# A change to a kernel

A Trainium2 kernel in Tile. Each change is traced through the code before it is run; then its result is given, and at the end why.

## The inputs

From the reference program:

~~~python
D_MODEL = 1024
BATCH = 1
SEQ = 2048
DEPTH = 1
HEAD_DIM = 64
A_HEADS = 6
A_WIDTH = A_HEADS * HEAD_DIM
DILATED_PATTERNS = ((128, 1), (512, 4), (2048, 16))
B_HEADS = 6
B_NOPE = 64
B_ROPE = 32
B_VDIM = 64
Q_RANK = 192
KV_RANK = 128
B_WIDTH = B_HEADS * B_VDIM
ROPE_THETA = 10000.0
QBLOCK = 128
C_GROUPS = 4
C_GROUP_DIM = 64
C_WIDTH = C_GROUPS * C_GROUP_DIM
CHUNK = 128
MIX_WIDTH = A_WIDTH + B_WIDTH + C_WIDTH
D_FF = 4 * D_MODEL
ALPHA = (2 * DEPTH) ** 0.25
BETA = (8 * DEPTH) ** -0.25
EPS = 1e-5
NEG_INF = -1e30
OFF_CQ = 3 * A_WIDTH
OFF_CKV = OFF_CQ + Q_RANK
OFF_KPE = OFF_CKV + KV_RANK
OFF_U = OFF_KPE + B_ROPE
OFF_V = OFF_U + C_WIDTH
P_IN = OFF_V + C_WIDTH
kernel_name = 'hybrid_dilated_mla_sgu_deepnorm_encoder'
_first_inputs = setup_inputs
_narrow_inputs = setup_inputs
~~~

The reference program's inputs, by name, type and shape:

~~~text
x: float32 [1, 2048, 1024]
w_in: float32 [1, 1024, 2016]
q_norm: float32 [1, 192]
w_q_up: float32 [1, 192, 576]
kv_norm: float32 [1, 128]
w_kv_up: float32 [1, 128, 768]
sgu_ln_g: float32 [1, 256]
sgu_ln_b: float32 [1, 256]
sgu_w: float32 [1, 4, 128, 128]
sgu_b: float32 [1, 4, 128]
mix_norm: float32 [1, 1024]
w_out: float32 [1, 1024, 1024]
ln1_g: float32 [1, 1024]
ln1_b: float32 [1, 1024]
w_ff1: float32 [1, 1024, 4096]
b_ff1: float32 [1, 4096]
w_ff2: float32 [1, 4096, 1024]
b_ff2: float32 [1, 1024]
ln2_g: float32 [1, 1024]
ln2_b: float32 [1, 1024]
~~~

## The kernel

This version passes the check below. Parts that the changes do not touch are left out, as marked.

~~~python
import math
import contextlib
from contextlib import ExitStack
import numpy as np
import concourse.bass as bass
import concourse.tile as tile
from concourse import mybir
from concourse._compat import with_exitstack
from concourse.masks import make_identity
F32 = mybir.dt.float32
F32R = mybir.dt.float32r
BF16 = mybir.dt.bfloat16
AF = mybir.ActivationFunctionType
ALU = mybir.AluOpType
AX = mybir.AxisListType
PSUM = bass.MemoryType.PSUM
DRAM = bass.MemoryType.DRAM
S = 2048
DM = 1024
DFF = 4096
P = 128
NH = 6
HD = 64
EPS = 1e-5
ALPHA = 2.0 ** 0.25
TB = 512
NB = S // TB
NT = S // P
KD = DM // P
SLOPES = [float(np.float32(2.0 ** (-8.0 * (i + 1) / NH))) for i in range(NH)]
DILS = (1, 4, 16)
BIG = 1e30
OFFX = 60
RB = 3
ME = 3
LLAG = 4
LATE_ROWS = 2
U_STEP = 1
U_LAST = 2
N_LAST = 3
M_STEP = 2
XR = 4
W_CUT = (0, 256, 512, 1024)
G_GAP = 5
G_STEP = 3
X_BUFS = 9
RATE_P = 2.1
RATE_D = 0.75
RATE_O = 2.8
D_WAIT = 14
D_LAG = 2
D_GAP = 0
D_PREP = 0
D_MAX = 3
D_MRATE = 2.2
MP = 4
ON_POOL = "qks"
ALAG = 0
HP_L = 0
HP_PG = 50
HP_PW = 0
HP_PE = 0
HP_LS = 20
HP_LE = 0
HP_LP = 0
HP_LM = 50
HP_LA = 0
HP_LV = 0
HP_LF = 0
HP_LQ = 100
HP_LK = 100
HP_DM = -100
HP_DR = 0
HP_DS = 0
HP_DT = 0
HP_DE = 0
HP_DV = 100
HP_DC = 0
M0_LAG = 3
HP = dict(L=HP_L, PG=HP_PG, PW=HP_PW, PE=HP_PE, LS=HP_LS, LE=HP_LE, LP=HP_LP, LM=HP_LM, LA=HP_LA, LV=HP_LV, LF=HP_LF, LQ=HP_LQ, LK=HP_LK, DM=HP_DM, DR=HP_DR, DS=HP_DS, DT=HP_DT, DE=HP_DE, DV=HP_DV, DC=HP_DC)
MS_C = None
MS_M = None
MS_F = None
QB = 3
SSB = "av"
PTB = ("av", "st")
PT_AV = 1920
X_EARLY = 5
Q_TO = 18
def f(ap):
    return ap.bitcast(F32)
@with_exitstack
def hybrid_layer(ctx: ExitStack, tc: tile.TileContext, a):
    nc = tc.nc
    act, dve, pool, pe, sp = nc.scalar, nc.vector, nc.gpsimd, nc.tensor, nc.sync
    def sbuf(es, name, side="left", bufs=1):
        return es.enter_context(tc.tile_pool(name=name, bufs=bufs, side=side, reuse_waits="tile"))
    cpool = sbuf(ctx, "const")
    sm = sbuf(ctx, "small", bufs=2)
    dpool = ctx.enter_context(tc.tile_pool(name="scratch", bufs=1, space=DRAM))
    ppool = ctx.enter_context(tc.tile_pool(name="psum", bufs=1, space=PSUM))
    BANKS = dict(st=3, mx=3, av=1, ac=1)
    def bank(kind, nm, shape=(P, TB)):
        return ppool.tile(list(shape), F32, tag=kind, name=nm, bufs=BANKS[kind])
    ident = cpool.tile([P, P], F32, name="ident")
    make_identity(nc, ident)
    ones = cpool.tile([P, 2], F32, name="ones")
    pool.memset(ones, 1.0)
    mhalf = cpool.tile([P, 16], F32, name="mhalf")
    pool.memset(mhalf, -0.5)
    dt_ = lambda shape, nm: dpool.tile(shape, F32, name=nm)
# ... lines 112 to 121 left out
    x1T_d = [dt_([P, KD, S // 2], f"x1T_d{i}") for i in range(2)]
    xb_d = [dt_([TB, DM], f"xb_d{i}") for i in range(NB)]
    xx_d = [dt_([P, 14, TB], f"xx_d{i}") for i in range(KD // 2)]
    vv_d = [[dt_([P, 14, TB], f"vv_d{c}{i}") for i in range(2)] for c in range(DFF // TB)]
    hid_d = [[dt_([P, 4, TB], f"hid_d{i}_{j}") for j in range(NB)] for i in range(8)]
    def hp(k):
        return tc.high_priority(HP[k]) if HP.get(k) else contextlib.nullcontext()
    def dma(out, in_):
        sp.dma_start(f(out) if out.dtype == F32R else out, f(in_) if in_.dtype == F32R else in_)
    def put(out, in_):
        act.dma_start(f(out) if out.dtype == F32R else out, f(in_) if in_.dtype == F32R else in_)
    def mm3(ps, wh, wl, xh, xl, first, last, reopen=False):
        pe.matmul(ps, wh, xh, start=first, stop=False, skip_group_check=reopen)
        pe.matmul(ps, wl, xh, start=False, stop=False, skip_group_check=reopen)
        pe.matmul(ps, wh, xl, start=False, stop=last, skip_group_check=reopen)
    def rstd(sp_pool, out, var, n, scale, tag):
        t = sp_pool.tile([P, 16], F32, tag=tag, name=tag)
        dve.tensor_scalar(t[:, :n], var, scale, EPS, ALU.mult, ALU.add)
        pool.tensor_tensor(out, t[:, :n], mhalf[:, :n], op=ALU.pow)
    def bcast(ap, n=P):
        return ap.to_broadcast([n, ap.shape[-1]])
    def spread(ps, cols):
        for j in range(cols.shape[-1]):
            pe.transpose(ps[:, j * P:(j + 1) * P], cols[:, j:j + 1].to_broadcast([P, P]), ident)
    def load_x(pl, b, eng, bufs, raw, nr, wait=()):
        xs = []
        for k in range(KD):
            if k < len(wait):
                wait[k]()
            xr = raw.tile([P, TB], F32, tag="xr", name=f"xr{b}_{k}", bufs=nr)
            dma(xr, a["xT"][:, k, b * TB:(b + 1) * TB])
            xh = pl.tile([P, TB], F32R, tag="xh", name=f"xh{b}_{k}", bufs=bufs)
            xl = pl.tile([P, TB], F32R, tag="xl", name=f"xl{b}_{k}", bufs=bufs)
# ... lines 155 to 158 left out
    def load_wf(pl, nm, src, tag, bufs, w=1024, two=False, raw=None):
        wr = (raw or pl).tile([P, 1024], F32, tag="wfr", name=f"wfr{nm}", bufs=2)
        if two:
            dma(wr[0:64, :w], src)
            dma(wr[64:128, :w], src)
        else:
            dma(wr[:, :w], src)
        wh = pl.tile([P, w], F32R, tag=f"{tag}h", name=f"{tag}h{nm}", bufs=bufs)
        wl = pl.tile([P, w], F32R, tag=f"{tag}l", name=f"{tag}l{nm}", bufs=bufs)
        act.copy(wh, wr[:, :w])
        dve.tensor_tensor(wl, wr[:, :w], f(wh), op=ALU.subtract)
        return wh, wl
    def latent_columns(xp):
        with ExitStack() as es:
# ... lines 173 to 176 left out
            def acc_bank(nm):
                count[0] += 1
                return bank(("st", "mx")[count[0] % 2], nm)
            gains = up.tile([P, 3], F32, name="gains")
            rr = {}
            def columns(b, xs, ws):
                craw = op.tile([P, 3, TB], F32, tag="craw", name=f"craw{b}")
                ssq = bank("av", f"ssq{b}", (P, 2, 4))
                sq = []
                for i in range(3):
# ... lines 187 to 191 left out
                    q = op.tile([P, TB], F32, tag="sq", name=f"sq{i}_{b}", bufs=3)
# ... lines 193 to 199 left out
                r = op.tile([P, 2, 4], F32, tag="rr", name=f"rr{b}")
# ... lines 201 to 204 left out
            def norm(b, craw):
                cn = [op.tile([P, 3, TB], F32R, tag=f"cn{x}", name=f"cn{x}{b}", bufs=1) for x in "hl"]
                for g, tiles in ((0, (0, 1)), (1, (2,))):
                    rb = acc_bank(f"rb{b}{g}")
                    spread(rb, rr[b][:, g])
                    for i in tiles:
                        h = cn[0][:, i]
                        cr = craw[:, i]
                        if i == 1:
                            cr = op.tile([P, TB], F32, tag="c1", name=f"c1{b}")
# ... lines 215 to 223 left out
            def spill(src, dst, nm):
                st = op.tile([P, TB], F32, tag="st", name=f"sp{nm}", bufs=4)
                act.copy(st, src)
                put(dst, st)
            def rotate(pe_, sw, rows, tb, dst, nm, cs):
                t1 = op.tile([P, TB], F32, tag="st", name=f"rt1{nm}", bufs=4)
                t2 = op.tile([P, TB], F32, tag="st", name=f"rt2{nm}", bufs=4)
                dve.tensor_tensor(t1[:rows], pe_, cs[0][:rows], op=ALU.mult)
                dve.tensor_tensor(t2[:rows], sw, cs[1][:rows], op=ALU.mult)
                dve.tensor_tensor(t1[:rows], t1[:rows], t2[:rows], op=ALU.add)
                dma(dst[0:rows, tb], t1[:rows])
            def up_project(b, craw, cn, ws):
                w0, w1, w2 = ws
                tb = slice(b * TB, (b + 1) * TB)
                cs = [op.tile([P, TB], F32, tag=f"tb{x}", name=f"tb{x}{b}") for x in "cs"]
                for x in range(2):
                    dma(cs[x], a["cs"][x][:, tb])
                kr = op.tile([P, TB], F32, tag="st", name=f"kr{b}", bufs=4)
                dve.tensor_copy(kr[0:32], craw[64:96, 1])
                ks = op.tile([P, TB], F32, tag="st", name=f"ks{b}", bufs=4)
# ... lines 244 to 267 left out
                for t in range(4):
# ... lines 269 to 271 left out
                    st = op.tile([P, TB], F32, tag="st", name=f"spv{b}_{t}", bufs=4)
# ... lines 273 to 275 left out
            def gating_columns(b, xs, t):
                tk = slice(t * P, (t + 1) * P)
                ps = acc_bank(f"psg{t}_{b}")
                for k in range(KD):
                    wh, wl = wg[k // 2]
                    kc = slice((k % 2) * 512, (k % 2) * 512 + 512)
                    mm3(ps, xs[k][0][:, tk], xs[k][1][:, tk], wh[:, kc], wl[:, kc], k == 0, k == KD - 1)
                    if k % 4 == 3:
                        yield
                u = op.tile([P, 512], F32, tag="gu", name=f"gu{t}_{b}")
                act.activation(u, ps, AF.Gelu_apprx_tanh)
                put(uv_d[b][:, t], u)
            raw = wp.tile([P, 1024], F32, tag="wfr", name="wfrc0", bufs=2)
            ws = [tuple(wp.tile([P, 1024], F32R, tag=f"wc{x}", name=f"wc{x}c0", bufs=7) for x in "hl")]
            def piece(i, j):
                dma(raw[:, i:j], a["wf"][0][:, i:j])
                act.copy(ws[0][0][:, i:j], raw[:, i:j])
                dve.tensor_tensor(ws[0][1][:, i:j], raw[:, i:j], f(ws[0][0][:, i:j]), op=ALU.subtract)
            first = [lambda i=i, j=j: piece(i, j) for i, j in zip(W_CUT, W_CUT[1:])]
            craw, uw, wg, work = {}, None, [], []
            def step(n=1):
                for _ in range(n):
                    if work and next(work[0], 1) == 1:
                        work.pop(0)
# ... lines 300 to 326 left out
    def projection(es, xp, xs):
        with es:
# ... lines 329 to 331 left out
            wsh = up.tile([P, 4, P], F32R, name="wsh")
            wsl = up.tile([P, 4, P], F32R, name="wsl")
            lng = up.tile([P, 256], F32, name="lng")
            lnb = up.tile([P, 256], F32, name="lnb")
            bs = up.tile([P, 4], F32, name="bs")
            def consts():
                dma(lng, bcast(a["sgu_g"]))
                dma(lnb, bcast(a["sgu_lb"]))
                dma(bs, a["sgu_bT"])
                wsr = op.tile([P, 4, P], F32, tag="st", name="wsr")
                dma(wsr, a["sguT"])
                act.copy(wsh, wsr)
                pool.tensor_tensor(wsl, wsr, f(wsh), op=ALU.subtract)
            def gate(b, UV):
                U, V = UV[:, :, 0:256], UV[:, :, 256:512]
                mv = op.tile([P, 4, 2], F32, tag="mv", name=f"mv{b}")
                for j in range(4):
                    bst = op.tile([P, 6], F32, tag="bst", name=f"bst{b}_{j}")
# ... lines 350 to 352 left out
                rv = op.tile([P, 4], F32, tag="rv", name=f"rv{b}")
                rstd(op, rv, mv[:, :, 1], 4, 1.0, "rst")
                vh = up.tile([P, 4, 256], F32R, tag="vh", name=f"vh{b}")
# ... lines 356 to 360 left out
                for q in range(2):
                    vl = up.tile([P, 4, P], F32R, tag="vl", name=f"vl{b}_{q}")
# ... lines 363 to 372 left out
                sc = op.tile([P, 4], F32, tag="sc", name=f"sc{b}")
                for j in range(4):
                    jk = op.tile([P, 256], F32, tag="jk", name=f"jk{b}_{j}", bufs=1)
                    act.activation(jk, U[:, j], AF.Square, accum_out=sc[:, j:j + 1])
                rc = op.tile([P, 4], F32, tag="rc", name=f"rc{b}")
# ... lines 378 to 382 left out
                for ft in range(2):
# ... lines 384 to 386 left out
                    st = op.tile([P, TB], F32, tag="st", name=f"sty{b}_{ft}")
# ... lines 388 to 390 left out
            def gates():
                for b in range(NB):
                    UV = up.tile([P, 4, 512], F32, tag="UV", name=f"UV{b}")
                    dma(UV, uv_d[b])
                    for _ in range(G_GAP):
                        yield
                    yield from gate(b, UV)
            def load_w(nm, src):
                w = src.shape[-1]
                wr = wp.tile([P, 768], F32, tag="wr", name=f"wr{nm}")
                dma(wr[:, :w], src)
                h = wp.tile([P, 768], F32R, tag="wh", name=f"wh{nm}", bufs=4)
                l = wp.tile([P, 768], F32R, tag="wl", name=f"wl{nm}", bufs=4)
                with hp("PW"):
                    act.copy(h[:, :w], wr[:, :w])
                    dve.tensor_tensor(l[:, :w], wr[:, :w], f(h[:, :w]), op=ALU.subtract)
                return h, l
            side = [gates()]
            def step_side():
                while side:
                    with hp("PG"):
                        if next(side[0], 1) == 1:
                            side.pop(0)
                        else:
                            return
            for b in (NB - 1, *range(NB - 1)):
# ... lines 417 to 419 left out
                for i in range(6):
# ... lines 421 to 433 left out
                    sh = op.tile([P, TB], F32R, tag="sh", name=f"sh{i}_{b}")
                    sl = op.tile([P, TB], F32R, tag="sl", name=f"sl{i}_{b}")
# ... lines 436 to 442 left out
                for t in range(4):
# ... lines 444 to 452 left out
                    va = op.tile([P, TB], F32, tag="st", name=f"va{b}_{t}")[:, :384]
# ... lines 454 to 459 left out
    def latent(done):
        SC = 96.0 ** -0.5
        LAG = LLAG
# ... lines 463 to 469 left out
        K = [[sets[i].tile([97, S], F32R, name=f"K{x}{i}") for x in "HL"] for i in range(2)]
        VV = {}
        vraw = {}
        def split_k(t, rows, raw, c):
            with hp("LK"):
                act.copy(t[0][rows, c], raw[rows])
                (pool if "k" in ON_POOL else dve).tensor_tensor(t[1][rows, c], raw[rows], f(t[0][rows, c]), op=ALU.subtract)
        def load_k(h, b):
            tb = slice(b * TB, (b + 1) * TB)
            raw = qp.tile([96, TB], F32, tag="raw", name=f"kr{h}_{b}", bufs=2)
            dma(raw[0:64], kn_d[h // 2][(h % 2) * 64:(h % 2) * 64 + 64, tb])
            rows = slice(0, 64)
            if h < 2:
                dma(raw[64:96], kp_d[:, tb])
                rows = slice(0, 96)
                if b == 0:
                    pool.memset(f(K[h][0][96:97]), 1.0)
            return lambda: split_k(K[h % 2], rows, raw, tb)
        def load_v(h, c):
            if c == 0:
                VV[h] = sets[h % 2].tile([P, NT, P], F32R, tag="VV", name=f"VV{h}")
            raw = qp.tile([P, 8, 64], F32, tag="vraw", name=f"vraw{h}_{c}", bufs=1)
            t = slice(8 * c, 8 * c + 8)
            dma(raw, vb_d[h // 2][:, t, (h % 2) * 64:(h % 2) * 64 + 64])
            def split():
                act.copy(VV[h][:, t, 0:64], raw)
                pool.tensor_tensor(VV[h][:, t, 64:128], raw, f(VV[h][:, t, 0:64]), op=ALU.subtract)
            return split
        def load_q(h, b):
            tb = slice(b * TB, (b + 1) * TB)
            s = dict(h=h, b=b)
            raw = qp.tile([96, TB], F32, tag="raw", name=f"qr{h}_{b}", bufs=2)
            dma(raw[0:64], qn_d[h // 2][(h % 2) * 64:(h % 2) * 64 + 64, tb])
            dma(raw[64:96], qp_d[h // 4][(h % 4) * 32:(h % 4) * 32 + 32, tb])
            for x in "HL":
                s["Q" + x] = qp.tile([97, TB], F32R, tag=f"Q{x}", name=f"Q{x}{h}_{b}")
            def split():
                with hp("LQ"):
                    act.copy(s["QH"][0:96], raw)
                    (pool if "q" in ON_POOL else dve).tensor_tensor(s["QL"][0:96], raw, f(s["QH"][0:96]), op=ALU.subtract)
            s["split"] = split
            s["m16"] = qp.tile([P, 4, 4], F32, tag="m16", name=f"m16{h}_{b}")
            s["c"] = 0
            return s
        def max_to(s, lim):
            kh = K[s["h"] % 2][0]
            while s["c"] < lim:
# ... lines 517 to 523 left out
                if c == 15:
                    m4 = qp.tile([P, 4], F32, tag="m4", name=f"m4{s['h']}_{s['b']}")
# ... lines 526 to 530 left out
        def score(s, kt):
# ... lines 532 to 540 left out
            pr = ep.tile([P, TB], F32, tag="pr", name=f"pr{nm}", bufs=MP)
            ph = ep.tile([P, TB], F32R, tag="ph", name=f"ph{nm}")
            pl = ep.tile([P, TB], F32R, tag="pl", name=f"pl{nm}")
# ... lines 544 to 553 left out
        def add_up(s, kt, pr):
            if kt == 0:
                s["pr"] = pr
                return
            old = s["pr"] if kt == 1 else s["ac"]
            if kt == 1:
                s["ac"] = bank("ac", f"acp{s['h']}_{s['b']}")
            if kt == NT - 1:
                s["ac"] = fp.tile([P, TB], F32, tag="ac", name=f"ac{s['h']}_{s['b']}", bufs=2)
            with hp("LA"):
                dve.tensor_tensor(s["ac"], old, pr, op=ALU.add)
        def value(s, kt, ph, pl):
            h, b = s["h"], s["b"]
            if kt == 0:
                s["av"] = bank("av", f"av{h}_{b}")
            with hp("LV"):
                pe.matmul(s["av"], VV[h][:, kt], ph, start=(kt == 0), stop=False)
                pe.matmul(s["av"], VV[h][:, kt], pl, start=False, stop=(kt == NT - 1))
            if kt == NT - 1:
                while sums and sums[0][0] is s:
                    add_up(*sums.pop(0))
                finish(s)
        due = []
        def finish(s):
            h, b = s["h"], s["b"]
            nm = f"{h}_{b}"
            y = fp.tile([64, TB], F32, tag="y", name=f"y{nm}", bufs=2)
# ... lines 581 to 583 left out
            rc = fp.tile([P, 4], F32, tag="rc", name=f"rc{nm}")
            def den():
                dn = bank("mx", f"dn{nm}", (P, 4))
                for j in range(4):
                    pe.matmul(dn[:, j:j + 1], s["ac"][:, j * P:(j + 1) * P], ones[:, 0:1], start=True, stop=True)
                dve.reciprocal(rc, dn)
            def store():
                rb = bank("mx", f"rb{nm}")
                spread(rb, rc)
                dve.tensor_tensor(y, y, rb[0:64], op=ALU.mult)
                r0 = (h % 2) * 64
                dma(y_d[3 + h // 2][b][r0:r0 + 64], y)
                done.add((h, b))
            due.append([2, den])
            due.append([4, store])
        def tick():
            for e in due:
                e[0] -= 1
            while due and due[0][0] <= 0:
                due.pop(0)[1]()
# ... lines 604 to 666 left out
    def dilated():
# ... lines 668 to 671 left out
        dp = es.enter_context(tc.tile_pool(name="ad", bufs=2, space=DRAM))
        D = fp.tile([P, 256], F32, name="D")
        dma(D, a["dist"])
        KB = fp.tile([65, S], F32R, name="KB")
        pool.memset(f(KB[64:65]), 1.0)
        def prep(h):
# ... lines 678 to 680 left out
            QA = qp.tile([P, S], F32R, tag="QA", name=f"QA{h}")
            QB = qp.tile([65, S], F32R, tag="QB", name=f"QB{h}")
            KA = qp.tile([P, S], F32R, tag="KA", name=f"KA{h}")
            s.update(QA=QA, QB=QB, KA=KA, KB=KB, V=[], bias=[])
            def load(c):
                cs_ = slice(c * 1024, (c + 1) * 1024)
                dma(QA[0:64, cs_], qa_d[hp][0][rows, cs_])
                dma(KA[0:64, cs_], ka_d[hp][0][rows, cs_])
                dma(QA[64:128, cs_], qa_d[hp][0][rows, cs_])
                dma(KA[64:128, cs_], ka_d[hp][1][rows, cs_])
                dma(QB[0:64, cs_], qa_d[hp][1][rows, cs_])
            s["parts"] = [lambda: load(0), lambda: load(1)]
            def rest():
                for p, d in enumerate(DILS):
                    bt = qp.tile([P, 256], F32, tag=f"bias{p}", name=f"bias{h}_{p}")
                    act.activation(bt, D, AF.Copy, scale=-8.0 * SLOPES[h] * d)
                    s["bias"].append(bt)
            s["parts"].insert(0, rest)
            def values(p):
                d = DILS[p]
                v = qp.tile([P, d, NT // d, 66], F32, tag=f"v{p}", name=f"v{h}_{p}", bufs=1)
                src = va_d[:, h * HD:(h + 1) * HD].rearrange("(n p r) c -> p r n c", r=d, p=P)
                pool.memset(v[:, :, :, 64:65], 1.0)
                for r in range(d if d == 4 else 1):
                    if d == 16:
                        dma(v[:, :, 0, 0:64], src[:, :, 0])
                    else:
                        dma(v[:, r, :, 0:64], src[:, r])
                s["V"].append(v.rearrange("p r n c -> p (r n) c")[:, :, 0:65])
            s["values"] = values
            s["mc"] = [qp.tile([P, 16], F32, tag=f"mc{p}", name=f"mc{h}_{p}") for p in range(3)]
            s["u"] = 0
            return s
        def tok(ap, d, r, i0, n):
            if d == 1:
                return ap[:, i0:i0 + n]
            return ap[:, r + i0 * d:r + (i0 + n - 1) * d + 1:d]
        def wide(p, tl, j):
            r, n, w0, w, o = tl[j]
            pitch = TB // len(tl)
            if p == 2:
                return 0, P, (j * pitch, j * pitch + (2 * P if j < len(tl) - 1 else P))
            return min(w0, S // DILS[p] - 256), 256, (j * pitch, j * pitch + 256)
        def cols(ap, p, tl, j):
            r, n, w0, w, o = tl[j]
            m0, m, (c0, c1) = wide(p, tl, j)
            if p == 2 and c1 - c0 > P:
                return ap.rearrange("p (i r) -> p r i", r=16)[:, r:r + 2, :]
            return tok(ap, DILS[p], r, m0, m)
        def bank_cols(ps, p, tl, j):
            m0, m, (c0, c1) = wide(p, tl, j)
            out = ps[:, c0:c1]
            return out.rearrange("p (r i) -> p r i", i=P) if p == 2 and c1 - c0 > P else out
        def at(p, tl, j):
            return wide(p, tl, j)[2][0] + tl[j][2] - wide(p, tl, j)[0]
        def tiles(p):
            d = DILS[p]
            L = S // d
            out = []
            for r in range(d):
                for n in range(L // P):
                    w0, w1 = max(0, n * P - 64), min(L, n * P + 192)
                    out.append((r, n, w0, w1 - w0, w0 - (n * P - 64)))
            return out
# ... lines 745 to 750 left out
        NU = len(units)
        NU0 = sum(u[0] == 0 for u in units)
        def max_to(s, lim):
            while s["u"] < lim:
# ... lines 755 to 758 left out
                with hp("DM"):
# ... lines 760 to 762 left out
                    for j, (r, n, w0, w, o) in enumerate(tl):
                        col = {0: n, 1: n * 4 + r, 2: r}[p]
                        jk = ep.tile([P, 256], BF16, tag="jk", name=f"jk{s['h']}_{u}_{j}", bufs=1)
# ... lines 766 to 772 left out
        def first_max(s):
            h = s["h"]
            md = s["md"] = dp.tile([3, S], F32, tag="md", name=f"md{h}")
            ps = bank("mx", f"amt{h}")
            mt = qp.tile([16, P], F32, tag="mt", name=f"amt{h}s", bufs=1)
            pe.transpose(ps[0:16, 0:P], s["mc"][0], ident)
            act.copy(mt, ps[0:16, 0:P])
            dma(md[0:1].rearrange("o (n p) -> (o n) p", p=P), mt)
        def max_done(s):
# ... lines 782 to 784 left out
            m3 = qp.tile([P, 3, 16], F32, tag="m3", name=f"m3{h}")
            dma(m3, md.rearrange("t (p r) -> p t r", p=P))
            mm = qp.tile([P, 16], F32R, tag="mm", name=f"mm{h}")
            def row():
                with hp("DR"):
                    dve.tensor_reduce(mm, m3.rearrange("p t r -> p r t"), AX.X, ALU.max, negate=True)
                    mr = dp.tile([1, S], F32, tag="mr", name=f"amr{h}")
                    dma(mr.rearrange("o (p r) -> (o p) r", p=P), f(mm))
                    dma(f(s["QB"][64:65, :]), mr)
            due.append([2, row])
        due = []
        def tick():
            for e in due:
                e[0] -= 1
            while due and due[0][0] <= 0:
                due.pop(0)[1]()
# ... lines 801 to 819 left out
        first, last = {}, {}
# ... lines 821 to 823 left out
        def score(s, u):
# ... lines 825 to 834 left out
            tt = ep.tile([P, TB], F32, tag="tt", name=f"tt{nm}", bufs=2)
            pr = ep.tile([P, TB], F32, tag="pr", name=f"apr{nm}", bufs=D_LAG + 1)
# ... lines 837 to 891 left out
        def finish(s):
            h, acc = s["h"], s["acc"]
            dd = dp.tile([1, S], F32, tag="dd", name=f"dd{h}")
            dma(dd, acc[64:65, :])
            dc = fp.tile([P, 16], F32, tag="dc", name=f"dc{h}")
            dma(dc, dd.rearrange("o (p r) -> (o p) r", p=P))
            rc = fp.tile([P, 16], F32, tag="rc", name=f"arc{h}")
            rd = dp.tile([1, S], F32, tag="rd", name=f"ard{h}")
            def inv():
                dve.reciprocal(rc, dc)
                dma(rd.rearrange("o (p r) -> (o p) r", p=P), rc)
            def store(q):
                rb = ep.tile([64, TB], F32, tag="rb", name=f"arb{h}_{q}", bufs=RB)
                qs = slice(q * TB, (q + 1) * TB)
                dma(rb, bcast(rd[:, qs], 64))
                (pool if "s" in ON_POOL else dve).tensor_tensor(acc[0:64, qs], acc[0:64, qs], rb, op=ALU.mult)
                r0 = (h % 2) * 64
                dma(y_d[h // 2][q][r0:r0 + 64], acc[0:64, qs])
# ... lines 910 to 922 left out
        for h in range(NH):
# ... lines 924 to 930 left out
            cur["acc"] = fp.tile([65, S], F32, tag="acc", name=f"acc{h}", bufs=2)
# ... lines 932 to 959 left out
    def mixers(first):
        stg = a.get("stages", "cpldof")
        done = set()
        A = latent(done) if "l" in stg else None
# ... lines 964 to 977 left out
        def loop():
            nonlocal A, early, acc
            while A is not None or fillers:
# ... lines 981 to 983 left out
                with hp("L"):
                    if A is not None and next(A, 1) == 1:
                        A = None
# ... lines 987 to 996 left out
        def rest():
            for _ in ffn or ():
                pass
        sched(MS_F, rest)
    def layer_norm(t, sums, g, b, nm, junk, store, eng, stats=None, mul=None):
        nm_ = sm.tile([P, 1], F32, tag="lm", name=f"lm{nm}", bufs=4)
        vs = sm.tile([P, 2], F32, tag="lv", name=f"lv{nm}", bufs=4)
        r = sm.tile([P, 1], F32, tag="lr", name=f"lr{nm}", bufs=4)
        nr = sm.tile([P, 1], F32, tag="ln", name=f"ln{nm}", bufs=4)
        def mean():
            if stats is not None:
                dve.bn_aggr(vs, stats)
                dve.tensor_scalar(nm_, vs[:, 0:1], -1.0, 0.0, ALU.mult, ALU.add)
                return
            dve.tensor_scalar(nm_, sums[:, 0:1], sums[:, 1:2], -1.0 / DM, ALU.add, ALU.mult)
            for n in range(2):
                act.activation(junk(f"lj{nm}{n}"), t[n], AF.Square, bias=nm_, accum_out=vs[:, n:n + 1])
        def scale():
            if stats is not None:
                rstd(sm, r, vs[:, 1:2], 1, 1.0, "lrs")
            else:
                v = sm.tile([P, 1], F32, tag="lw", name=f"lw{nm}")
                dve.tensor_tensor(v, vs[:, 0:1], vs[:, 1:2], op=ALU.add)
                rstd(sm, r, v, 1, 1.0 / DM, "lrs")
            dve.tensor_tensor(nr, nm_, r, op=ALU.mult)
        def apply():
            dve.scalar_tensor_tensor(t[0], t[0], nm_, g[0], ALU.add, ALU.mult)
            act.activation(t[1], t[1], AF.Identity, bias=nr, scale=r)
            dve.scalar_tensor_tensor(t[0], t[0], r, b[0], ALU.mult, ALU.add)
            (mul or pool).tensor_tensor(t[1], t[1], g[1], op=ALU.mult)
            eng.tensor_tensor(t[1], t[1], b[1], op=ALU.add)
            store()
        return [mean, scale, apply]
    def out_projection(done):
        OB = 256
# ... lines 1032 to 1040 left out
        mix = rp.tile([P, 8], F32, name="mix")
        dma(mix, a["mixT"])
        def page(pl, tag, nm, bufs, dt=F32, w=TB):
            return pl.tile([P, w], dt, tag=tag, name=nm, bufs=bufs)
        def ht(nm):
            return page(hp, "ht", nm, 8)
        def rows(src, nm):
            out = []
            for n in range(2):
                t = rp.tile([P, TB], F32, name=f"{nm}{n}")
                dma(t, bcast(src[:, n * TB:(n + 1) * TB]))
                out.append(t)
            return out
        wo = {}
        def load_w(k, n):
            wr = ht(f"wor{k}_{n}")
            dma(wr, a["w_out"][k * P:(k + 1) * P, n * TB:(n + 1) * TB])
            h, l = page(wp, "wo", f"woh{k}_{n}", 32, F32R), page(wp, "wo", f"wol{k}_{n}", 32, F32R)
            def split():
                act.activation(h, wr, AF.Copy, scale=mix[:, k:k + 1])
                dve.scalar_tensor_tensor(l, wr, mix[:, k:k + 1], f(h), ALU.mult, ALU.subtract)
            wo[k, n] = h, l
            return split
        blocks = {}
        def raws(ob):
# ... lines 1066 to 1082 left out
            r = sm.tile([P, 4], F32, tag="r", name=f"orr{ob}")
# ... lines 1084 to 1089 left out
        def operand(ob, k):
            yr, rb, ys = blocks[ob]
            t = yr[k]
            if k < 6:
                g = k // 3
                pool.tensor_tensor(t, t, rb[:, g * OB:(g + 1) * OB], op=ALU.mult)
            hl = page(op, "y", f"y{ob}_{k}", 11, F32R)
            act.copy(hl[:, 0:OB], t)
            (pool if k % 2 else dve).tensor_tensor(hl[:, OB:], t, f(hl[:, 0:OB]), op=ALU.subtract)
            ys[k] = hl
        due = []
        def tick():
            for e in due:
                e[0] -= 1
            while due and due[0][0] <= 0:
                due.pop(0)[1]()
        def store(ob, t, xt):
            row = ob * OB + t * P
            for q in range(2):
                pt = bank(PTB[q] if (NH - 1, NB - 1) in done and row >= PT_AV else "mx", f"pt{row}_{q}")
                for j in range(4):
                    pe.transpose(pt[:, j * P:(j + 1) * P], xt[q][:, j * P:(j + 1) * P], ident)
                st = ht(f"xT{row}_{q}")
                act.copy(st, pt)
                r0 = row % 1024
                dma(x1T_d[row // 1024][:, 4 * q:4 * q + 4, r0:r0 + P], st.rearrange("p (k c) -> p k c", c=P))
            for n in range(2):
                dve.scalar_tensor_tensor(xt[n], xt[n], ALPHA, bff2[n], ALU.mult, ALU.add)
                dma(xb_d[row // TB][row % TB:row % TB + P, n * TB:(n + 1) * TB], xt[n])
            if row + P == S // 2:
                done.add("half")
        NO = S // OB
# ... lines 1122 to 1133 left out
        def advance(ob):
            if ob >= NO or not ready(ob):
                return
            if ob not in blocks:
                raws(ob)
                todo.extend([None] * 5 + [lambda k=k: operand(ob, k) for k in (6, 7, 0, 1, 2, 3, 4, 5)])
            elif todo:
                e = todo.pop(0)
                if e is not None:
                    e()
        last = []
        for ob in range(NO):
# ... lines 1146 to 1153 left out
            for t in range(2):
                row = ob * OB + t * P
                xt = []
                sums = sm.tile([P, 2], F32, tag="sums", name=f"sums{row}", bufs=4)
# ... lines 1158 to 1188 left out
    PAGES = dict(X=32, X1=8, X2=8, X4=8, wc=10, wr=8, sx=3, ht=10, xr=12)
    ORDER = ((1, "a"), (5, "c"), (6, "a"), (3, "c"), (7, "a"), (2, "b"), (4, "a"))
    FRESH = (1, 5, 2)
    LAST = ((1, "a"), (5, "c"), (2, "b"), (6, "a"), (3, "c"), (7, "a"), (4, "a"))
    def feed_forward(done):
        with ExitStack() as es:
            pr = sbuf(es, "fr", "right")
            pools = {}
            bf1 = pr.tile([P, DFF // P], F32, name="bf1")
            dma(bf1, a["b_ff1T"])
            def page(kind, nm, dt=F32):
                return pools.get(kind, pr).tile([P, TB], dt, tag=kind, name=nm, bufs=PAGES[kind])
            def parts(kind, raw, nm, eng):
                h, l = page(kind, f"{nm}h", F32R), page(kind, f"{nm}l", F32R)
                act.copy(h, raw)
                eng.tensor_tensor(l, raw, f(h), op=ALU.subtract)
                return h, l
            def combine(kind, x, y, op, nm, eng):
                t = page(kind, nm)
                eng.tensor_tensor(t, x, y, op=op)
                return t
            def row_pages(kind, src, nm):
                out = []
                for n in range(2):
                    t = page(kind, f"{nm}{n}")
                    dma(t, bcast(src[:, n * TB:(n + 1) * TB]))
                    out.append(t)
                return out
            def load_page(kind, src, nm, view=None):
                t = page(kind, nm)
                dma(t if view is None else t.rearrange("p (k c) -> p k c", c=view), src)
                return t
            def left(A, kind, nm, pools, kinds=None):
                out, t = {}, {}
                def put_(p, raw):
                    out[p] = parts((kinds or {}).get(p, kind), raw, f"{nm}{p}", pool if p in pools else dve)
                def p5():
                    t[0] = combine("sx", A[1, 0], A[1, 1], ALU.add, f"{nm}s", pool)
                    put_(5, t[0])
                def p6():
                    pool.tensor_tensor(t[0], t[0], A[0, 0], op=ALU.subtract)
                    put_(6, t[0])
                def p3():
                    pool.tensor_tensor(t[0], A[0, 1], t[0], op=ALU.subtract)
                    put_(3, t[0])
                def p7():
                    pool.tensor_tensor(A[0, 0], A[0, 0], A[1, 0], op=ALU.subtract)
                    put_(7, A[0, 0])
                return out, {1: lambda: put_(1, A[0, 0]), 5: p5, 6: p6, 3: p3, 7: p7,
                             2: lambda: put_(2, A[0, 1]), 4: lambda: put_(4, A[1, 1])}
            def right(B, n, nm, late):
                out = {}
                def put_(p, raws):
                    kind = {1: "X1", 2: "X2", 4: "xr" if n == 2 else "X4"}.get(p, "X")
                    out[p] = [parts(kind, raws[i], f"{nm}{p}{i}", dve) for i in range(n)]
                def sub(o, x, y):
                    for i in range(n):
                        (dve if i % 2 else pool).tensor_tensor(o[i], x[i], y[i], op=ALU.subtract)
                def p5():
                    sub(B[0, 0], B[0, 1], B[0, 0])
                    put_(5, B[0, 0])
                def p6():
                    sub(B[0, 0], B[1, 1], B[0, 0])
                    put_(6, B[0, 0])
                def p7():
                    sub(B[0, 1], B[1, 1], B[0, 1])
                    put_(7, B[0, 1])
                    late()
                def p4():
                    sub(B[0, 0], B[1, 0], B[0, 0])
                    put_(4, B[0, 0])
                return out, {1: lambda: put_(1, B[0, 0]), 5: p5, 6: p6, 3: lambda: put_(3, B[1, 1]), 7: p7,
                             2: lambda: put_(2, B[1, 0]), 4: p4}
            turn = [0]
            def first_bank(nm):
                turn[0] += 1
                return bank("mx" if turn[0] % 4 else "ac", nm)
            def hidden_rounds(bf1):
                rounds = []
                for hf in range(2):
                    big = {}
                    for c in range(DFF // 256):
                        rounds.append(hidden_round(hf, c, big, bf1))
                return rounds
            def hidden_round(hf, c, big, bf1):
# ... lines 1274 to 1277 left out
                def load_x(k, b):
                    big["B"][k, b] = [load_page("xr", x1T_d[hf][:, 4 * k + i, b * TB:(b + 1) * TB], f"x{hf}{k}{b}{i}")
                                      for i in range(4)]
                if c == 0 and hf:
                    big["X"] = {}
                    preps.insert(0, {p: (lambda p=p: fetch(big["X"], p, {1: "X1", 2: "X2", 4: "X4"}.get(p, "X"), xx_d, "X1"))
                                     for p in KEPT})
                elif c == 0:
                    big["B"] = {}
                    big["X"], bp = right(big["B"], 4, f"X{hf}", lambda: load_x(1, 0))
                    preps.insert(0, bp)
                def load():
                    for j in range(2):
                        for k in range(2):
                            A[j, k] = load_page("wr", a["w1"][2 * c + j][:, 4 * k * P:4 * (k + 1) * P], f"A{nm}{j}{k}")
                    if c == 0 and not hf:
                        for k, b in ((0, 0), (0, 1), (1, 1)):
                            load_x(k, b)
                bias = [bf1[:, 2 * c + j:2 * c + j + 1] for j in range(2)]
                def store(j, b, u):
                    ft = 2 * c + j
                    dma(hid_d[ft // 4][2 * hf + b][:, ft % 4], u)
                def square(j, b, u):
                    dve.scalar_tensor_tensor(u, u, 0.0, u, ALU.max, ALU.mult)
                    store(j, b, u)
                def run(p, bk, second=False):
                    if p in FRESH:
# ... lines 1305 to 1320 left out
                    elif p == 7:
                        pool.tensor_tensor(acc[7], acc[7], acc[5], op=ALU.add)
                        square(1, 1, acc[7])
                    elif p == 2:
                        dve.tensor_tensor(acc[1], acc[1], ps, op=ALU.add)
                        square(0, 0, acc[1])
                    elif p == 4:
                        t = page("ht", f"t4{nm}")
                        act.activation(t, ps, AF.Relu, bias=bias[1])
                        act.activation(t, t, AF.Square)
                        store(1, 0, t)
                return load, preps, run
            KEPT = (1, 5, 6, 4, 2, 7, 3)
            def kept_right(source, dst, nm):
                done_ = []
                def store():
                    while done_:
                        d, t = done_.pop(0)
                        dma(d, t)
                B = {(k, b): load_page("xr", source(k, b), f"{nm}{k}{b}") for k, b in ((0, 0), (1, 0), (0, 1), (1, 1))}
                yield
                for n, p in enumerate(KEPT):
                    raw = B[{1: (0, 0), 5: (0, 0), 6: (0, 0), 4: (0, 0), 2: (1, 0), 7: (0, 1), 3: (1, 1)}[p]]
                    x = {5: (0, 1), 6: (1, 1), 4: (1, 0), 7: (1, 1)}.get(p)
                    if x:
                        (pool if p in (5, 4) else dve).tensor_tensor(raw, B[x], raw, op=ALU.subtract)
                    h = page("xr", f"{nm}{p}h", F32R)
                    act.copy(h, raw)
                    l = page("xr", f"{nm}{p}l", F32R) if n < 3 else raw.bitcast(F32R)
                    dve.tensor_tensor(l, raw, f(h), op=ALU.subtract)
                    store()
                    done_.extend([(dst[:, 2 * n], h), (dst[:, 2 * n + 1], l)])
                    yield
                store()
                yield
            def first_right():
                for i in range(KD // 2):
                    yield from kept_right(lambda k, b: x1T_d[1][:, 4 * k + i, b * TB:(b + 1) * TB], xx_d[i], f"U{i}")
            def second_right():
                for c in range(DFF // TB):
                    for i in range(2):
                        r0 = lambda k: (4 * c + 2 * k + i) * P
                        yield from kept_right(lambda k, b: a["w_ff2"][r0(k):r0(k) + P, b * TB:(b + 1) * TB], vv_d[c][i], f"V{c}{i}")
            def fetch(out, p, kind, src, nm):
                n = 2 * KEPT.index(p)
                out[p] = []
                for i, d in enumerate(src):
                    hl = [page(kind, f"{nm}{p}{i}{x}", F32R) for x in "hl"]
                    for x in range(2):
                        dma(hl[x], d[:, n + x])
                    out[p].append(hl)
            def second_rounds():
                acc, late, gb = {}, [], {}
                rounds = []
                for c in range(DFF // TB):
                    big = {}
                    for g in range(4):
                        rounds.append(second_round(c, g, big, acc, late, gb))
                return rounds, late
            def second_round(c, g, big, acc, late, gb):
                nm = f"{c}_{g}"
                end = c == DFF // TB - 1
                A, bks = {}, {}
                H, prep = left(A, "wc", f"H{nm}", (3, 7, 2, 4), {2: "ht", 4: "ht"})
                preps = [prep]
                if g == 0:
                    big["W"] = {}
                    preps.insert(0, {p: (lambda p=p: fetch(big["W"], p, {1: "X1", 2: "X2", 4: "xr"}.get(p, "X"), vv_d[c], f"V{c}"))
                                     for p in KEPT})
                if c == 0 and g == 0:
                    order = []
# ... lines 1392 to 1394 left out
                    def residual(lo, hi):
                        for m, n in order[lo:hi]:
                            acc[m, n] = load_page({0: "X1", 20: "X2", 24: "X4"}.get(lo, "X"), xb_d[m // 4][(m % 4) * P:(m % 4 + 1) * P, n * TB:(n + 1) * TB], f"acc{m}{n}")
                    preps.append({p: (lambda i=i: residual(4 * i, 4 * i + (8 if i == 6 else 4)))
                                  for i, p in enumerate((1, 5, 6, 3, 7, 2, 4))})
                def load():
                    for j in range(2):
                        for k in range(2):
                            A[j, k] = load_page("wr", hid_d[c][g][:, 2 * k:2 * k + 2, 256 * j:256 * j + 256], f"A{nm}{j}{k}", 256)
                    if end and g == 1:
                        gb["g"] = row_pages("xr", a["ln2_g"], "g2")
                        gb["b"] = row_pages("xr", a["ln2_b"], "b2")
                sums, norms = {}, []
                def run(p, bk):
                    for i in range(2):
# ... lines 1410 to 1423 left out
                        if g == 3:
                            dve.tensor_tensor(t, ps, t, op=ALU.add)
                            if m not in sums:
                                sums[m] = sm.tile([P, 2, 6], F32, tag="stats", name=f"fs{m}", bufs=4)
                            dve.bn_stats(sums[m][:, n], t)
                        else:
                            if m not in sums:
                                sums[m] = sm.tile([P, 2], F32, tag="sums", name=f"fs{m}", bufs=4)
                            dve.scalar_tensor_tensor(t, ps, 1.0, t, ALU.mult, ALU.add, accum_out=sums[m][:, n:n + 1])
                        if p == ((3 if j == 0 else 4) if end and g == 3 else 2 if j == 0 else 4):
                            def store(m=m):
                                for n in range(2):
                                    dma(a["out"][m * P:(m + 1) * P, n * TB:(n + 1) * TB], acc[m, n])
                            norms.append(layer_norm([acc[m, 0], acc[m, 1]], sums[m], gb["g"], gb["b"], f"b{m}", lambda nm: page("sx", nm), store, dve if m >= 14 else pool,
                                                    sums[m] if g == 3 else None))
                    if norms and (len(norms) == 4 or g == 3):
# ... lines 1440 to 1446 left out
            def prepare(r, p):
                if r < len(rounds):
                    for e in rounds[r][1]:
                        e[p]()
# ... lines 1451 to 1454 left out
            for _ in range(5):
                wpreps.pop(0)()
            yield
            pools["X1"] = sbuf(es, "fx1", "right")
# ... lines 1459 to 1471 left out
            pools["X2"] = pools["X4"] = sbuf(es, "fx4")
            for i, (p, bk) in enumerate(ORDER):
                if i >= max(X_EARLY, 1):
                    with tc.high_priority(OFFX):
                        xprep[p]()
                for _ in range(2):
                    if wpreps and i:
                        wpreps.pop(0)()
            for e in wpreps:
                e()
            rounds[2][0]()
            for i, (p, bk) in enumerate(ORDER):
                if i >= 2:
                    rounds[0][2](p, bk)
# ... lines 1486 to 1489 left out
            ahead = second_right()
            first = len(rounds) - 4 * (DFF // TB)
            early = first_right()
            early_slots = {(r, i) for r in range(3, 12) for i in (0, 2, 4, 6)}
            slots = {(r, i) for r in range(first - 11, first - 2) for i in (1, 4)}
            slots |= {(first + 4 * c + g, i) for c in range(DFF // TB - 1) for g in range(3) for i in range(1, 7)}
            half = DFF // 256
            groups, r = [], 2
            while r < len(rounds):
                n = 2 if r in (half - 2, half) else 1
                groups.append(range(r, r + n))
                r += n
            for k, g in enumerate(groups):
                for i, (p, bk) in enumerate(LAST if final in g else ORDER):
                    for r in g:
                        if len(g) > 1:
# ... lines 1506 to 1511 left out
                    r = g[0]
                    if (r, i) in slots:
                        next(ahead)
                    if (r, i) in early_slots:
                        next(early)
                    for _ in range(3 if r == final else 2):
                        if late and (i < 6 or r == final):
                            e = late.pop(0)
                            if e:
                                e()
# ... lines 1522 to 1527 left out
    def sched(names, fn):
        if names is None:
            return fn()
        with tc.manual_schedule(engines={getattr(mybir.EngineType, n) for n in names.split()} if names else None):
            return fn()
    stages = a.get("stages", "cpldof")
    for d, s in a.get("feed", {}).items():
        for t, src in s(locals()):
            dma(t, src)
    es = ExitStack()
    xp = sbuf(es, "x")
    first = (es, xp, sched(MS_C, lambda: latent_columns(xp)))
    mixers(first)
    for d, s in a.get("dump", {}).items():
        for t, dst in s(locals()):
            dma(dst, t)
def _layout(v):
    c = np.ascontiguousarray
# ... lines 1546 to 1550 left out
    cols = np.concatenate([np.arange(cq, cq + 192), np.arange(kpe, kpe + 32), kpe + swap,
                           np.arange(ckv, ckv + 128), np.arange(0, 768)])
    wf = w[:, cols].reshape(KD, P, 9, P).transpose(2, 1, 0, 3).reshape(9, P, KD * P)
    rows = lambda t: c(t.reshape(KD, P, -1).transpose(1, 0, 2).reshape(P, -1))
    wq = n["w_q_up"][0].reshape(192, NH, 96)
    qpe, qsw = wq[:, :, 64:], wq[:, :, 64 + swap]
# ... lines 1557 to 1561 left out
    gain[:, 1] = np.tile(n["q_norm"][0][128:], 2)
# ... lines 1563 to 1567 left out
    off = np.where(off <= 64, off, np.float32(BIG)).astype(np.float32)
    row = lambda k: n[k].reshape(1, -1)
    return dict(
        x=x, xT=c(x.T.reshape(KD, P, S).transpose(1, 0, 2)), wf=c(wf), wg=rows(w[:, 1504:2016]), wv=rows(w[:, 768:1152]),
        wq0=c(wq[:128]), wq1=c(wq[128:]), wkv=c(np.concatenate([wkv[:, :, 0].reshape(128, 384), wkv[:, :, 1].reshape(128, 384)], axis=1)),
        cgain=gain, cs=c(np.stack([np.tile(np.concatenate([co, co]), (4, 1)), np.tile(np.concatenate([-si, si]), (4, 1))])), dist=off,
        sguT=c(n["sgu_w"][0].transpose(2, 0, 1)), sgu_bT=c(n["sgu_b"][0].T), sgu_g=row("sgu_ln_g"), sgu_lb=row("sgu_ln_b"),
        mixT=c(n["mix_norm"][0].reshape(8, P).T), w_out=n["w_out"][0], ln1_g=row("ln1_g"), ln1_b=row("ln1_b"),
        w1=c(n["w_ff1"][0].reshape(KD, P, DFF // P, P).transpose(2, 1, 0, 3).reshape(DFF // P, P, KD * P)), b_ff1T=c(n["b_ff1"][0].reshape(DFF // P, P).T),
        w_ff2=n["w_ff2"][0], b_ff2=row("b_ff2"), ln2_g=row("ln2_g"), ln2_b=row("ln2_b"),
    )
def kernel(**inputs):
    import concourse.bacc as bacc
    from concourse.bass_utils import run_bass_kernel_spmd
    nc = bacc.Bacc("TRN2", target_bir_lowering=False, num_devices=1)
    arrays, args = {}, {}
    for name, t in _layout(inputs).items():
        t = np.ascontiguousarray(t)
        arrays[f"in_{name}"] = t
        args[name] = nc.dram_tensor(f"in_{name}", t.shape, mybir.dt.from_np(t.dtype), kind="ExternalInput").ap()
    args["out"] = nc.dram_tensor("out_0", (S, DM), F32, kind="ExternalOutput").ap()
# ... lines 1589 to 1593 left out
~~~

## The check

Each version is built for the chip and then run in the instruction-level simulator with its race detector on. The run must end, and the outputs must be finite and agree with the reference within bounds. A version can fail by a data race, a semaphore race, a deadlock, NaN or inf, wrong values, a read of memory that it has not written, or a refusal by the build. The simulator fills memory that was never written with NaN and refuses most reads of bytes that still belong to an earlier tile. Tile gives a tile its slot at its first write; tiles of one tag take their slots in the order in which the code first writes them, while other ready work may be reordered; a deadlock over slots is found when the kernel is built.

## Change 1, to the kernel above

~~~diff
--- before.py
+++ after.py
@@ -1331,36 +1331,57 @@
                         store(1, 0, t)
                 return load, preps, run
             KEPT = (1, 5, 6, 4, 2, 7, 3)
-            def kept_right(source, dst, nm):
-                done_ = []
-                def store():
-                    while done_:
-                        d, t = done_.pop(0)
-                        dma(d, t)
+            def kept_right(source, dst, nm, other, done_):
                 B = {(k, b): load_page("xr", source(k, b), f"{nm}{k}{b}") for k, b in ((0, 0), (1, 0), (0, 1), (1, 1))}
-                yield
-                for n, p in enumerate(KEPT):
-                    raw = B[{1: (0, 0), 5: (0, 0), 6: (0, 0), 4: (0, 0), 2: (1, 0), 7: (0, 1), 3: (1, 1)}[p]]
-                    x = {5: (0, 1), 6: (1, 1), 4: (1, 0), 7: (1, 1)}.get(p)
-                    if x:
-                        (pool if p in (5, 4) else dve).tensor_tensor(raw, B[x], raw, op=ALU.subtract)
+                at = {1: (0, 0), 5: (0, 0), 6: (0, 0), 4: (0, 0), 2: (1, 0), 7: (0, 1), 3: (1, 1)}
+                def sub(p, eng):
+                    eng.tensor_tensor(B[at[p]], B[{5: (0, 1), 6: (1, 1), 4: (1, 0), 7: (1, 1)}[p]], B[at[p]], op=ALU.subtract)
+                def split(p):
+                    n, raw = KEPT.index(p), B[at[p]]
                     h = page("xr", f"{nm}{p}h", F32R)
                     act.copy(h, raw)
                     l = page("xr", f"{nm}{p}l", F32R) if n < 3 else raw.bitcast(F32R)
                     dve.tensor_tensor(l, raw, f(h), op=ALU.subtract)
-                    store()
+                    flush(done_)
                     done_.extend([(dst[:, 2 * n], h), (dst[:, 2 * n + 1], l)])
+                yield
+                split(1)
+                yield
+                sub(5, other)
+                yield
+                split(5)
+                yield
+                sub(6, dve)
+                yield
+                split(6)
+                sub(7, dve)
+                sub(4, other)
+                yield
+                for p in (4, 2, 7, 3):
+                    split(p)
+                    if p != 3:
+                        yield
+            def flush(done_):
+                while done_:
+                    d, t = done_.pop(0)
+                    dma(d, t)
+            def first_right():
+                done_ = []
+                for i in range(KD // 2):
+                    yield from kept_right(lambda k, b: x1T_d[1][:, 4 * k + i, b * TB:(b + 1) * TB], xx_d[i], f"U{i}", dve, done_)
                     yield
-                store()
+                flush(done_)
                 yield
-            def first_right():
-                for i in range(KD // 2):
-                    yield from kept_right(lambda k, b: x1T_d[1][:, 4 * k + i, b * TB:(b + 1) * TB], xx_d[i], f"U{i}")
             def second_right():
+                done_ = []
                 for c in range(DFF // TB):
                     for i in range(2):
                         r0 = lambda k: (4 * c + 2 * k + i) * P
-                        yield from kept_right(lambda k, b: a["w_ff2"][r0(k):r0(k) + P, b * TB:(b + 1) * TB], vv_d[c][i], f"V{c}{i}")
+                        yield from kept_right(lambda k, b: a["w_ff2"][r0(k):r0(k) + P, b * TB:(b + 1) * TB], vv_d[c][i],
+                                              f"V{c}{i}", pool, done_)
+                        yield
+                    flush(done_)
+                    yield
             def fetch(out, p, kind, src, nm):
                 n = 2 * KEPT.index(p)
                 out[p] = []
@@ -1489,10 +1510,10 @@
             final = len(rounds) - 1
             ahead = second_right()
             first = len(rounds) - 4 * (DFF // TB)
+            slots = set([(r, i) for r in range(first - 12, first - 1) for i in (1, 4)][:21])
+            slots |= {(first + 4 * c + g, i) for c in range(DFF // TB - 1) for g in range(3) for i in range(7)}
             early = first_right()
-            early_slots = {(r, i) for r in range(3, 12) for i in (0, 2, 4, 6)}
-            slots = {(r, i) for r in range(first - 11, first - 2) for i in (1, 4)}
-            slots |= {(first + 4 * c + g, i) for c in range(DFF // TB - 1) for g in range(3) for i in range(1, 7)}
+            early_slots = {(r, i) for r in range(3, 13) for i in (0, 2, 4, 6)} | {(13, 1)}
             half = DFF // 256
             groups, r = [], 2
             while r < len(rounds):
~~~

### Trace

1. The hunks in order.
   - `kept_right` gains `other` and `done_`. Its loop over `KEPT` becomes explicit `sub(p, eng)` and `split(p)` calls with more yields. It touches tag "xr" (`PAGES` gives 12 slots) and DRAM `xx_d[i]` / `vv_d[c][i]`, pages 0..13.
   - The inner `store()` becomes `flush(done_)`, and the list is now owned by the caller.
   - `first_right` and `second_right` yield after each unit. They flush at the end of everything and at the end of each `c`, respectively.
   - `slots` and `early_slots` get new ranges. No PSUM bank, semaphore, shape or pool size is altered.

2. Does the subtraction chain still give the same values? The old order on `B[0,0]` was: p1 raw; p5 = B01 − B00; p6 = B11 − B00; p4 = B10 − B00. The new order is split(1), sub(5), split(5), sub(6), split(6), sub(7), sub(4), then splits 4, 2, 7, 3.
   - sub(5) overwrites B00 after split(1) has traced its reads, and sub(6) follows split(5). sub(4) follows split(6). For p1, p5 and p6 `n < 3`, so `l` is its own page and B00 is only read.
   - sub(7) writes B01 = B11 − B01. The only other reader of the old B01 is sub(5), which is earlier. B11 is still raw, because split(3) comes last.
   - sub(4) reads B10 before split(2) overwrites it in place through `raw.bitcast(F32R)`.
   - The operand order `B[x], raw` and the destination are unchanged. Tile orders the in-place accesses by their tile history. The values are identical.

3. Page index: `n = KEPT.index(p)`, with `dst[:, 2 * n]` and `dst[:, 2 * n + 1]`. For p = 1, 5, 6, 4, 2, 7, 3, n is 0..6, so pages 0..13 of 14 are each written once per unit. `fetch` uses `2 * KEPT.index(p)`, the same map. The splits also run in `KEPT` order.

4. Yield count of one unit: (1) after the loads; (2) split 1; (3) sub 5; (4) split 5; (5) sub 6; (6) split 6 with subs 7 and 4; (7) split 4; (8) split 2; (9) split 7. Then split 3 returns without a yield, and the caller's `yield` is the tenth.
   - `first_right`: 4 × 10 = 40, plus one flush and yield = 41. `early_slots`: rounds 3..12 give 10 × 4 = 40, plus (13, 1) = 41. There is no StopIteration, and the final flush is reached.
   - `second_right`: per `c` 2 × 10 + 1 = 21, and 8 × 21 = 168. The list for `range(first - 12, first - 1)` has 11 × 2 = 22 entries cut to 21; then 7 × 3 × 7 = 147 follow. The sum is 168, exact.
   - For comparison, the old counts were 9 × 4 = 36 against 9 × 4, and 9 × 16 = 144 against 18 + 126. Both agree.

5. Round numbers. `hidden_rounds` gives 2 × 16 = 32 rounds and `second_rounds` 8 × 4 = 32, so with both in `rounds` there are 64 and `first` = 32. `half` is 16, so the pairs are (14, 15) and (16, 17). The slots test `r = g[0]`. Early slots lie in 3..13 and ahead slots in 20..30 and from 32, all outside the pairs, so none is skipped.

6. Is every page of `xx_d` written before `fetch` for round 16 reads it? The lines that call `prepare` are left out. The 41 steps place unit 3's split(3) at step 40, slot (12, 6). That split's flush issues p7's stores, and every earlier part was flushed before. Only p3's two pages wait for (13, 1).
   - The X pages for p = 5, 6, 3, 7 number 4 × 4 × 2 = 32, all of `PAGES["X"]`. Rounds 14 and 15 still use the first half's X, so a refill for round 16 belongs after their uses.
   - Even a fetch during round 13 would take p = 3 at index 3 of `ORDER`, after (13, 1). The RAW order on DRAM is then tracked.

7. The same question for `vv_d[0]`: the last flush is at slot (30, 1), and `fetch` is a prep of round 32. A fetch in round 31 is later; one in round 30 would again reach p = 3 only at index 3. For `c` = 1 the slots are rounds 32, 33, 34 with i = 0..6. Step 20 is (34, 5) and the flush is (34, 6), the same last slot that the old final `store()` had. For the last, `c` = 7, rounds 56..58 produce it and round 60 uses it.

8. Late binding: `source` uses `i`, `c` and `r0` only while `B` is built, which is the unit's first step, before the loop variables advance. `dst` is passed by value. `flush` is defined in the enclosing scope before any generator runs. `done_` persists, so p3's tiles of one unit reach the next unit's split(1).

9. Does the postponed p3 store deadlock tag "xr"? During the second half, p4 of W holds `fetch(... 4: "xr")`: 2 sources × 2 = 4 slots, leaving 8.
   - Start of a unit's successor: p7's stores were issued at split(3). Pending are h3 and B11 (2). Four B' loads make 6; h1' and l1' make 8. With W's 4 that is exactly 12. Only then does `flush(done_)` issue p3's stores, which frees 2.
   - split(5)': B' 4, h1, l1, h5, l5 = 8; p3's stores are already traced. p1 is flushed next.
   - split(6)': B' 4, h5, l5, h6, l6 = 8, fits; p5 is flushed next.
   - split(4)': B' 4, h6, l6, h4 = 7. split(2)': p6 is gone, so B' 4, h4, h2 = 6. split(7)': B00 and h4 are stored, so at most 5 to 6.
   In every case the slot needed is released by a DMA traced earlier on the same queue.

10. At the change of `c`: the flush at (34, 6) issues all kept stores before the next W4 fetch. Old W4 4 + new W4 4 = 8, then B at (36, 0) makes 12. h1 needs one more slot at (36, 1), which the old W4 gives after round 35's p = 4 matmuls, in the earlier round. The exact place of `run` is left out, but those uses belong to a preceding round. In the last `c` no unit runs, so `row_pages("xr", ...)` adds 4 + 4 page uses within the 12.

11. Rounds 3..13 and 20..30: the initial X loads on "xr" are released by the first round's `right` before round 3. W4 is not yet there. The pool is 12 against a need of 8. B for `U0` is still loaded at (3, 0), so `x1T_d[1]` is read no earlier than before. `vv_d` reads `w_ff2`, an input, so starting at round 20 needs nothing produced.

12. Engines: `other` is `dve` or `pool`. The subtract is F32 SBUF to SBUF with full 128-partition tiles starting at partition 0, so the Vector hang rule for inputs in different quadrants, which the Trainium skill states, has no case here. No PSUM operand meets GpSimd.

13. Weighing: the values, page indices, yield counts and fetch order all close. The riskiest access is the split(1)' allocation at exactly 12 "xr" slots before `flush(done_)`; the p7 stores issued in split(3) close it. The unseen `prepare` lines leave a small remainder. The forecast is a pass.

Verdict before the run: it passes the check (chance of passing: 88 in 100).

### Result

The version passed the check.

## Why change 1 passed

A near version produced NaN or inf:

~~~text
NonfiniteError: xx_d3_143 has 65536 nan elements, 100%
~~~

From that version to this one:

~~~diff
--- before.py
+++ after.py
@@ -1356,5 +1356,4 @@
                 split(6)
                 sub(7, dve)
-                yield
                 sub(4, other)
                 yield
~~~

Each generator is advanced only by `next(early)` and `next(ahead)` in its listed slots, and no printed line drains it afterwards. So the code's own rule is that the slot count must reach the last `flush(done_)`.

A unit of `kept_right` has nine yields and its caller adds one. `first_right` therefore needs 4 × 10 + 1 = 41 steps, and `early_slots` gives 10 × 4 + 1 = 41, because `| {(13, 1)}` was added. `second_right` needs 8 × 21 = 168; the slots are 21 + 147 = 168.

The near version has one more `yield`, between `sub(7, dve)` and `sub(4, other)`. A unit then takes 11 steps and `first_right` needs 45, still against 41. Unit 3 begins at step 34, so step 41 is its eighth, `split(4)`, whose flush stores only the pages of p = 6. Pages 6 to 13 of `xx_d[3]` are never written.

The message names `xx_d3_143` with 65536 NaN elements, 128 × 512, which is one whole page. The likely reader is a `dma(hl[x], d[:, n + x])` in `fetch`. By the same count `second_right` would need 184 against 168, a later shortfall that the message does not reach. Tracing sub 7 and sub 4 in one step keeps the counts equal.

On a chip. No chip run of this version is shown, and a pass in the simulator leaves that open.

The trace in hindsight. The forecast was right. Step 4 decided it: it counted ten steps a unit, 41 against 41 and 168 against 168, so that the final flush is reached. Step 13 ranked the "xr" slots as riskiest, but the near version broke on the step count.

Step 10 is false at "adds 4 + 4 page uses": `row_pages` makes two pages a call, so the two calls add 2 + 2.

Steps 6, 9 and 10 leaned partly on left-out lines, `prepare`'s callers and `run`. The pass settles, for the simulator only, that the `fetch` order and the exact 12-slot fit on "xr" build and run.

To carry over. When a generator spread over a fixed set of schedule slots gains, loses or moves a `yield`, recount its total steps against the slots: one that stops short of its last flush drops its last stores silently, and the buffer they should fill is read unwritten.
